# A change to a kernel

A Trainium2 kernel in raw Bass. Each change is traced through the code before it is run; then its result is given, and at the end why.

## The inputs

From the reference program:

~~~python
D_MODEL = 1024
BATCH = 1
SEQ = 128
DEPTH = 2
DEC_BATCH = 1
DEC_SEQ = 512
PAST_LEN = 128
GRID_W = 64
NORM_EPS = 1e-6
M_HEADS = 4
M_DH = 128
M_W = M_HEADS * M_DH
M_CHUNK = 64
G_HEADS = 4
G_DH = 128
G_W = G_HEADS * G_DH
G_CHUNK = 64
CONV_K = 5
A_HEADS = 8
A_KV = 2
A_DH = 64
A_GROUP = A_HEADS // A_KV
A_QW = A_HEADS * A_DH
A_KW = A_KV * A_DH
WINDOW = 128
A_BLOCK = 128
W_LEN = A_BLOCK + 2 * WINDOW
A_SCALE = A_DH ** -0.5
ROPE_BASE = 10000.0
P_HEADS = 8
P_NKEYS = 128
P_EXPERTS = P_NKEYS * P_NKEYS
P_DQ = 256
P_TOPK = 16
P_TOKBLOCK = 128
IN_SPLITS = (M_W, M_W, M_W, 2 * M_HEADS, 2 * M_HEADS, M_W,
             3 * G_W, 2 * G_HEADS, 2 * G_HEADS, G_W,
             A_QW, A_KW, A_KW, 3 * D_MODEL)
N_IN = sum(IN_SPLITS)
kernel_name = "hybrid_mlstm_gdn_swa_peer_diffusion_step"
F32 = jnp.float32
~~~

The reference program's inputs, by name, type and shape:

~~~text
x_prompt: float32 [1, 128, 1024]
x_sample: float32 [1, 512, 1024]
state_mlstm_C: float32 [1, 2, 2, 4, 128, 128]
state_mlstm_n: float32 [1, 2, 2, 4, 128]
state_mlstm_m: float32 [1, 2, 2, 4]
state_gdn_S: float32 [1, 2, 2, 4, 128, 128]
cache_attn_k: float32 [1, 2, 128, 2, 64]
cache_attn_v: float32 [1, 2, 128, 2, 64]
c: float32 [1, 1024]
c_ctx: float32 [1024]
ada_w: float32 [2, 1024, 6144]
ada_b: float32 [2, 6144]
norm1_g: float32 [2, 1024]
norm2_g: float32 [2, 1024]
w_in: float32 [2, 1024, 7968]
m_ig_b: float32 [2, 2, 4]
m_fg_b: float32 [2, 2, 4]
m_norm_g: float32 [2, 512]
g_conv_w: float32 [2, 5, 1536]
g_A_log: float32 [2, 2, 4]
g_dt_bias: float32 [2, 2, 4]
g_norm_g: float32 [2, 128]
a_qnorm_g: float32 [2, 64]
a_knorm_g: float32 [2, 64]
a_sink: float32 [2, 8]
w_br_m: float32 [2, 512, 1024]
w_br_g: float32 [2, 512, 1024]
w_br_a: float32 [2, 512, 1024]
w_out: float32 [2, 1024, 1024]
p_wq: float32 [2, 1024, 2048]
p_keys: float32 [2, 8, 2, 128, 128]
p_u: float32 [2, 16384, 1024]
p_v: float32 [2, 16384, 1024]
~~~

## The kernel

This version passes the check below. Parts that the changes do not touch are left out, as marked.

~~~python
import itertools
import math
import numpy as np
import concourse.bass as bass
from concourse import mybir
from contextlib import ExitStack, contextmanager
P = 128
DM = 1024
KD = DM // P
DEPTH = 2
NT = 5
TOK = NT * P
NH = 4
DH = 128
EPS = 1e-6
O_MQ, O_MK, O_MV, O_MI, O_MO = 0, 512, 1024, 1536, 1552
O_GQKV, O_GA, O_GZ = 2064, 3600, 3616
O_AQ, O_GATE = 4128, 4896
N_IN = 7968
AH, AKV, ADH = 8, 2, 64
A_SCALE = ADH ** -0.5
PH, PK, PTOP = 8, 128, 16
# ... lines 23 to 28 left out
COFF = {}
_o = 0
for _n, _w in _LAYOUT:
    COFF[_n] = (_o, _w)
    _o += _w
NCONST = _o
# ... lines 35 to 69 left out
    before = np.where(col >= row, 0.0, -BIG)
    after = np.where(col <= row, 0.0, -BIG)
# ... lines 72 to 76 left out
def program(nc, A, outs, scratch):
# ... lines 78 to 83 left out
    AX = mybir.AxisListType
    mm = nc.tensor.matmul
    tr = nc.tensor.transpose
    ds = bass.ds
    V, S, G = nc.vector, nc.scalar, nc.gpsimd
# ... lines 89 to 93 left out
    with top:
        def sb(scope, name, shape, dt=f32):
            return scope.enter_context(nc.sbuf_tensor(name, shape, dt))
        def sem(name):
            s = stage_scope[-1].enter_context(nc.semaphore(name))
            stage_sems.append(s)
            return s
# ... lines 101 to 109 left out
                    def _(pool):
                        pool.dma_reset()
                        for s in stage_sems:
                            pool.sem_clear(s)
                stage_scope.pop()
        pb = [top.enter_context(nc.psum_tensor(f"pb{i}", [P, 512], f32)) for i in range(8)]
        x = sb(top, "x", [P, NT, DM])
        ident = sb(top, "identity", [P, P])[:, :]
# ... lines 118 to 124 left out
        v4 = lambda a: a.rearrange("p (h s) -> p h s", h=4)
# ... lines 126 to 128 left out
        def chain(name, eng):
            if name not in chain_sem:
                chain_sem[name], chain_at[name] = sem(f"{name}_chain"), 0
            def link(ins):
                chain_at[name] += 1
                ins.then_inc(chain_sem[name], 1)
                eng.wait_ge(chain_sem[name], chain_at[name])
            return link
# ... lines 137 to 144 left out
                def _(sp):
                    sp.dma_start(ident[:, :], A["consts"][:, COFF["ident"][0]:COFF["ident"][0] + P]).then_inc(s_con, 16)
                    sp.dma_start(x[:, 0, :], A["x_prompt"][0, :, :]).then_inc(s_x, 16)
                    sp.dma_start(x[:, 1:NT, :], A["x_sample"][0, :, :].rearrange("(t p) d -> p t d", p=P)).then_inc(s_x, 16)
                    sp.wait_ge(s_con, 16)
                    sp.wait_ge(s_x, 32)
                @block.vector
                def _(dve):
                    V.memset(lbase[:, :], 0.0).then_inc(s_lb, 1)
                    dve.wait_ge(s_lb, 1)
                @block.scalar
                def _(act):
                    act.dma_start(condT[:, :, 0], A["c_ctx"].rearrange("(k p) -> p k", p=P), allow_slow_non_contiguous=True).then_inc(s_cd, 16)
                    act.dma_start(condT[:, :, 1], A["c"][0, :].rearrange("(k p) -> p k", p=P), allow_slow_non_contiguous=True).then_inc(s_cd, 16)
                    act.wait_ge(s_cd, 32)
                    S.activation(condT[:, :, :], condT[:, :, :], ACT.Silu).then_inc(s_sil, 1)
        hT = hS = con = ones = lev = levT = sel = yT = alpha = betar = cols = decbc = None
        def layer(l):
# ... lines 163 to 165 left out
            with ExitStack() as mix:
# ... lines 167 to 171 left out
                yT = {}
# ... lines 173 to 180 left out
                g_O = sb(mix, "g_O", [P, NT, 512])
# ... lines 182 to 196 left out
        def stage_modulation(l):
            ada_in = [sem(f"ada_in{k}") for k in range(KD)]
            ada_b_in, ada_done, mod_done, mod_out, s_sq, s_ms, s_rt, s_rs = [sem("ada_" + n) for n in (
                "bias_in", "product", "mod_done", "mod_out", "squared", "mean_square", "root", "rstd")]
            NCH = 4
            with ExitStack() as st:
# ... lines 203 to 207 left out
                rows = lambda n: slice(32 * n, 32 * n + 2)
                with nc.Block() as block:
                    @block.sync
                    def _(sp):
                        for k in range(KD):
                            sp.dma_start(W[:, k, :], A["ada_w"][l, k * P:(k + 1) * P, 0:NCH * 512]).then_inc(ada_in[k], 16)
                        for n in range(NCH):
                            sp.wait_ge(mod_done, n + 1)
                            sp.dma_start(modd[:, n * 512:(n + 1) * 512], mod[rows(n), :]).then_inc(mod_out, 16)
                        sp.wait_ge(mod_out, 16 * NCH)
                    @block.gpsimd
                    def _(pool):
                        for n in range(NCH):
                            pool.dma_start(bias[rows(n), :], A["ada_b"][l, None, n * 512:(n + 1) * 512].to_broadcast([2, 512])).then_inc(ada_b_in, 16)
                            if n >= 2:
                                pool.dma_start(gains[rows(n), :], A["norm1_g"][l, None, (n - 2) * 512:(n - 1) * 512].to_broadcast([2, 512])).then_inc(ada_b_in, 16)
                        pool.wait_ge(ada_b_in, 16 * (NCH + 2))
                    @block.tensor
                    def _(pe):
                        for k in range(KD):
                            pe.wait_ge(ada_in[k], 16)
                            for n in range(NCH):
                                last = mm(pb[n][rows(n), :], condT[:, k, :], W[:, k, n * 512:(n + 1) * 512], start=(k == 0), stop=(k == KD - 1))
                                if k == KD - 1:
                                    last.then_inc(ada_done, 1)
                    @block.scalar
                    def _(act):
                        for t in range(NT):
                            if t >= 2:
                                act.wait_ge(s_sq, t - 1)
                            S.activation(junk[:, t % 2, :], x[:, t, :], ACT.Square, accum_out=stats[:, 0, t:t + 1]).then_inc(s_sq, 1)
                        act.wait_ge(s_ms, 1)
                        S.activation(stats[:, 1, 0:NT], stats[:, 2, 0:NT], ACT.Sqrt).then_inc(s_rt, 1)
# ... lines 241 to 256 left out
        def norm_first(l, h, AB, proj_sems, chunks, Wb, Ws, ahead):
            s_in, s_mul, s_h, s_tr, s_evA, s_evV, con_in = [sem("nrm_" + n) for n in ("in", "mul", "h", "tr", "evA", "evV", "con_in")]
            w_in, w_hi, w_lo = proj_sems[0], proj_sems[1], proj_sems[2]
# ... lines 260 to 273 left out
                def _(pool):
                    ahead["gpsimd"](pool)
                    pool.wait_ge(w_hi, 1)
                    G.tensor_tensor(Ws[0][1][:, :, :], Wb[0][:, :, :], Ws[0][0][:, :, :], ALU.subtract).then_inc(w_lo, 1)
                @block.scalar
                def _(act):
                    act.wait_ge(w_in[0], 16)
                    S.activation(Ws[0][0][:, :, :], Wb[0][:, :, :], ACT.Copy).then_inc(w_hi, 1)
                    for t in range(NT):
                        for j in range(2):
                            act.wait_ge(s_tr, 2 * t + j + 1)
                            S.activation(hS[0][:, 4 * j:4 * j + 4, t * P:(t + 1) * P], v4(pb[2 * (t % 2) + j][:, :]), ACT.Copy).then_inc(s_evA, 1)
# ... lines 286 to 310 left out
        def gate_rows(l, scope, rowbuf):
# ... lines 312 to 341 left out
            def sync_after(sp):
                sp.wait_ge(r_mm, 4)
                for d, (r, e) in enumerate(((0, P - 1), (64, 0))):
                    sp.dma_start(new_m[0, l, d, :].rearrange("(h o) -> h o", o=1), m_[r:r + 4, e:e + 1]).then_inc(r_mout, 16)
                sp.wait_ge(r_mout, 32)
            def gpsimd(pool):
# ... lines 348 to 356 left out
                for q in range(4):
                    d, isg = q // 2, q % 2
                    for j in range(2):
# ... lines 360 to 362 left out
                        G.tensor_copy(w1[j][:, :, 32 * q:32 * q + 4], soft).then_inc(r_wc, 1)
                        G.tensor_copy(w2[j][:, :, 32 * q:32 * q + 4], other).then_inc(r_wc, 1)
            def tensor_at(pe, i):
# ... lines 366 to 376 left out
                if 16 <= i < 16 + NT:
                    t = i - 16
                    if t >= 2:
                        pe.wait_ge(r_col, t - 1)
# ... lines 381 to 387 stand in the diff
                elif i == 4:
                    act.wait_ge(r_absz, 1)
                    S.activation(e_, e_, ACT.Exp, scale=-1.0).then_inc(r_exp, 1)
# ... lines 391 to 459 left out
        CW = 256
        def weight_buffers(scope, name, n_raw=3):
            return ([sb(scope, f"{name}_W{i}", [P, KD, CW]) for i in range(n_raw)],
                    [[sb(scope, f"{name}_W{part}{i}", [P, KD, CW], f32r) for part in ("hi", "lo")] for i in range(2)])
# ... lines 464 to 467 left out
        def project(name, chunks, jobs, beside=None, nb=8, begun=None):
            beside = beside or {}
            in_, hi, lo, done, evA, evV, first_hi, first_lo, first_in = begun or project_sems(name)
# ... lines 471 to 474 left out
            def run(l, Wb, Ws):
                n_raw = len(Wb)
                with nc.Block() as block:
# ... lines 478 to 497 left out
                    def _(pool):
                        if "gpsimd" in beside:
                            beside["gpsimd"](pool)
                        for n in range(1, len(chunks)):
                            W, (Wh, Wl) = Wb[n % n_raw], Ws[n % 2]
                            pool.wait_ge(hi, n + 1 - base)
                            G.tensor_tensor(Wl[:, :, :], W[:, :, :], Wh[:, :, :], ALU.subtract).then_inc(lo, 1)
# ... lines 505 to 507 left out
                    def _(pe):
                        if "tensor" in beside:
                            beside["tensor"](pe)
                        for i, (n, kind, c, tokens, pieces, func) in enumerate(jobs):
# ... lines 512 to 515 left out
                            if i >= nb:
                                pe.wait_ge(evA if on_act[i - nb] else evV,
                                           act_before[i - nb + 1] if on_act[i - nb] else i - nb + 1 - act_before[i - nb + 1])
                            ready = (lambda k: pe.wait_ge(first_lo, k // 4 + 1) if k % 4 == 0 else None) if i == 0 and base else None
                            if kind == "rows":
                                last = product(pb[i % nb][:, 0:CW], lambda a, k: hS[a][:, k, c * P:(c + 1) * P], lambda a, k: Ws[n % 2][a][:, k, :], KD, ready)
                            else:
# ... lines 523 to 528 stand in the diff
                            act.wait_ge(in_[n % n_raw], 16 * (n // n_raw + 1 - (base if n % n_raw == 0 else 0)))
                            if n >= 2:
                                act.wait_ge(done, last_job[n - 2] + 1)
                            S.activation(Ws[n % 2][0][:, :, :], Wb[n % n_raw][:, :, :], ACT.Copy).then_inc(hi, 1)
                        if not begun:
                            for j in range(2):
                                act.wait_ge(first_in[j], 16)
                                ks = slice(4 * j, 4 * j + 4)
                                S.activation(Ws[0][0][:, ks, :], Wb[0][:, ks, :], ACT.Copy).then_inc(first_hi, 1)
                        if "scalar_first" in beside:
                            beside["scalar_first"](act)
                        for i, (n, kind, c, tokens, pieces, func) in enumerate(jobs):
                            if n + 1 < len(chunks) and (i == 0 or jobs[i - 1][0] != n):
                                weights_hi(n + 1)
                            if on_act[i]:
                                act.wait_ge(done, i + 1)
                                for out, a, b in pieces:
                                    src = pb[i % nb][:, a:b] if len(out.shape) == 2 else pb[i % nb][:, a:b].rearrange("p (h s) -> p h s", s=P)
# ... lines 547 to 553 stand in the diff
                            for j in range(2):
                                dve.wait_ge(first_hi, j + 1)
                                ks = slice(4 * j, 4 * j + 4)
                                V.tensor_tensor(Ws[0][1][:, ks, :], Wb[0][:, ks, :], Ws[0][0][:, ks, :], ALU.subtract).then_inc(first_lo, 1)
                        if "vector" in beside:
                            beside["vector"](dve, evA)
                        for i, (n, kind, c, tokens, pieces, func) in enumerate(jobs):
# ... lines 561 to 568 left out
        def stage_mlstm(l):
            ada_in = [sem(f"ada_in{b}") for b in range(4)]
            ada_b_in, ada_done, ada_sum, ada_gain, ada_out = [sem("ada_" + n) for n in ("bias_in", "product", "bias_added", "gained", "out")]
            (m_st_in, m_zero, m_kt, m_ktev, m_D, m_KQ, m_dm, m_E, m_S, m_inter, m_is, m_intra, m_num, m_kw, m_upd, m_C, m_out, m_O) = [
                sem("m_" + n) for n in ("state_in", "zeroed", "k_transposed", "k_tokens", "D", "KQ", "masked", "E", "S", "inter",
                                        "inter_scaled", "intra", "num", "k_weighted", "update", "C", "state_out", "O")]
            with ExitStack() as st:
                qk = sb(st, "m_qk", [P, 8, TOK])
                qT, kT = qk[:, 0:4, :], qk[:, 4:8, :]
# ... lines 578 to 589 left out
                with ExitStack() as wst:
                    ahead, beside = gate_rows(l, wst, rowbuf)
# ... lines 592 to 597 left out
                O = sb(st, "m_O", [P, NT, 512])
# ... lines 599 to 797 left out
        def finish_mixer(which, l, O, gate, gain, width):
            s_in, s_gg, s_sq, s_ms, s_rt, s_y, s_tr, s_ev = [sem(f"fin_{n}") for n in (
                "gain_in", "gate_gained", "squared", "mean_square", "root", "gated", "transposed", "evac")]
            with ExitStack() as st:
                sq = sb(st, f"fin_sq{which}", [P, NT * 4, DH])
                g = sb(st, f"fin_g{which}", [P, width])
                ms = sb(st, f"fin_ms{which}", [P, NT * 4])
                Oh = O[:, :, :].rearrange("p t (h e) -> p (t h) e", h=4)
                with nc.Block() as block:
                    @block.sync
                    def _(sp):
                        sp.dma_start(g[:, :], gain[l, None, :].to_broadcast([P, width])).then_inc(s_in, 16)
                    @block.scalar
                    def _(act):
                        for t in range(NT):
                            S.activation(sq[:, 4 * t:4 * t + 4, :], Oh[:, 4 * t:4 * t + 4, :], ACT.Square).then_inc(s_sq, 1)
                        act.wait_ge(s_ms, 1)
                        S.activation(ms[:, :], ms[:, :], ACT.Sqrt).then_inc(s_rt, 1)
                        for t in range(NT):
                            act.wait_ge(s_tr, t + 1)
                            S.activation(yT[which][:, :, t * P:(t + 1) * P], v4(pb[t % 2][:, :]), ACT.Copy).then_inc(s_ev, 1)
                    @block.vector
                    def _(dve):
# ... lines 821 to 825 left out
                        V.tensor_scalar(ms[:, :], ms[:, :], 1.0 / DH, EPS, ALU.mult, ALU.add).then_inc(s_ms, 1)
                        dve.wait_ge(s_rt, 1)
                        link(V.reciprocal(ms[:, :], ms[:, :]))
                        for t in range(NT):
                            dve.wait_ge(s_gg, t + 1)
                            for h in range(4):
                                hs = slice(h * DH, (h + 1) * DH)
                                last = V.scalar_tensor_tensor(out=O[:, t, hs], in0=O[:, t, hs], scalar=ms[:, 4 * t + h:4 * t + h + 1], in1=gate[:, t, hs],
                                                              op0=ALU.mult, op1=ALU.mult)
                            last.then_inc(s_y, 1)
                    @block.gpsimd
                    def _(pool):
                        pool.wait_ge(s_in, 16)
                        for t in range(NT):
                            gt_ = gate[:, t, :]
                            if width == DH:
                                G.tensor_tensor(v4(gt_), v4(gt_), g[:, None, :].to_broadcast([P, 4, DH]), ALU.mult).then_inc(s_gg, 1)
                            else:
                                G.tensor_tensor(gt_, gt_, g[:, :], ALU.mult).then_inc(s_gg, 1)
                    @block.tensor
                    def _(pe):
                        for t in range(NT):
                            pe.wait_ge(s_y, t + 1)
                            if t >= 2:
                                pe.wait_ge(s_ev, t - 1)
# ... lines 851 to 908 stand in the diff
            (a_small, a_ctx, a_sq, a_ms, a_rt, a_nrm, a_rp, a_kv, a_dup, a_trq, a_evq, a_trk, a_evk, a_sc, a_msk, a_nm, a_df, a_ex, a_es, a_pt,
             a_pe, a_pv, a_o, a_ot, a_oe) = [sem("a_" + n) for n in (
# ... lines 911 to 974 stand in the diff
                            V.tensor_tensor(X[:, AH:, :], X[:, AH:, :], gk[:, None, :].to_broadcast([P, AKV, ADH]), ALU.mult).then_inc(a_nrm, 1)
                            dve.wait_ge(a_nrm, t + 1)
                            if t > 0:
                                X4 = X.rearrange("p h (f j e) -> p h f j e", f=2, j=2)
                                Y4 = sq[:, t % 2, :].rearrange("p (h f j e) -> p h f j e", h=NQK, f=2, j=2)
                                sn = rot[:, 1, t - 1, :].rearrange("p (f j e) -> p f j e", f=2, j=2)
                                for j in range(2):
                                    link(V.tensor_tensor(Y4[:, :, :, j, :], X4[:, :, :, 1 - j, :],
# ... lines 983 to 995 stand in the diff
                                pool.wait_ge(a_rp, t)
                            src = (kc[:, 0, :] if t == NT else a[:, t, QW:QW + KVW]).rearrange("p (g e) -> p g e", g=AKV)
# ... lines 998 to 1018 stand in the diff
                    Oa = sb(sc_, "a_O", [P, 2, 512])
                    mx = sb(sc_, "a_mx", [P, 2, 4, AH])
                    lo = (0, 1, 1, 2, 3)
                    hi = (0, 2, 3, 4, 4)
                    nloc = [(hi[t] - lo[t] + 1) * P for t in range(NT)]
# ... lines 1024 to 1029 stand in the diff
                                for h in range(AH):
                                    i = 8 * t + h
                                    if i >= 4:
                                        pe.wait_ge(a_msk, i - 3)
                                    r = slice(64 * (h % 2), 64 * (h % 2) + 64)
                                    q = qT[r, h // 2, t * P:(t + 1) * P]
                                    last = mm(pb[i % 4][:, 0:nloc[t]], q, kT[r, h // 4, lo[t] * P:(hi[t] + 1) * P], start=True, stop=True)
# ... lines 1037 to 1060 left out
                            for t in range(NT):
# ... lines 1062 to 1075 left out
                                pv(t, AH - 1)
                            o_transpose(NT - 1)
                        @block.vector
                        def _(dve):
                            link = chain("dve", dve)
                            def mask(t):
# ... lines 1082 to 1087 stand in the diff
                                    if t:
                                        V.scalar_tensor_tensor(out=sc[:, b, h, 0:nk[t]], in0=pb[i % 4][:, 0:nk[t]], scalar=A_SCALE,
                                                               in1=amask[:, mask_at[t]:mask_at[t] + nk[t]], op0=ALU.mult, op1=ALU.add).then_inc(a_msk, 1)
# ... lines 1091 to 1093 left out
                                link(V.tensor_reduce(mx[:, b, 0, :], sc[:, b, :, 0:nk[t]], AX.X, ALU.max))
                                link(V.tensor_tensor(mx[:, b, 0, :], mx[:, b, 0, :], sink[:, :], ALU.max))
                                V.tensor_tensor(mx[:, b, 1, :], sink[:, :], mx[:, b, 0, :], ALU.subtract).then_inc(a_df, 1)
                                dve.wait_ge(a_df, t + 1)
                                V.tensor_scalar(mx[:, b, 0, :], mx[:, b, 0, :], -1.0, None, ALU.mult).then_inc(a_nm, 1)
                            def o_evac(t):
                                dve.wait_ge(a_ot, t + 1)
                                V.tensor_copy(yT[2][:, :, t * P:(t + 1) * P], v4(pb[7][:, :])).then_inc(a_oe, 1)
                            mask(0)
                            for t in range(NT):
# ... lines 1104 to 1112 left out
                                V.tensor_tensor(Oa[:, b, :].rearrange("p (h e) -> p h e", h=AH), pb[6][:, :].rearrange("p (h e) -> p h e", h=AH),
                                                mx[:, b, 3, :, None].to_broadcast([P, AH, ADH]), ALU.mult).then_inc(a_o, 1)
# ... lines 1115 to 1135 left out
        def stage_deltanet(l, O):
# ... lines 1137 to 1145 left out
            with ExitStack() as st:
# ... lines 1147 to 1154 left out
                with ExitStack() as cst:
# ... lines 1156 to 1170 left out
                    def conv(dve, evac):
# ... lines 1172 to 1176 left out
                        for c in range(CH):
                            dve.wait_ge(evac, 2 * c + 2)
# ... lines 1179 to 1181 left out
                            link(V.tensor_scalar(y, qkv[:, c, 0:TCONV], cw[:, c, 0:1], None, ALU.mult))
                            for j in range(1, 4):
                                link(V.scalar_tensor_tensor(out=y, in0=qkv[:, c, j:j + TCONV], scalar=cw[:, c, j:j + 1], in1=y,
# ... lines 1185 to 1191 stand in the diff
                                act.wait_ge(g_cv, c + 1)
                                S.activation(qkv[:, c, 0:P], cv[:, c % 3, 0:P], ACT.Silu)
                                S.activation(qkv[:, c, P:TOK], cv[:, c % 3, P + 2:TCONV], ACT.Silu).then_inc(g_si, 1)
                    with ExitStack() as wst:
                        project("gproj", [(A["w_in"], O_GQKV + CW * n) for n in range(6)], jobs,
                                dict(sync=load_taps, gpsimd=clear_pads, tensor=transpose_taps, vector=conv, scalar=silu))(
# ... lines 1198 to 1200 left out
                with ExitStack() as cst:
                    sq = sb(cst, "g_sq", [P, 2, TOK])
                    root = sb(cst, "g_root", [8, TOK])
# ... lines 1204 to 1206 left out
                    with nc.Block() as block:
                        @block.gpsimd
                        def _(pool):
                            link = chain("pool", pool)
                            link(G.memset(coef[:, 0:1], 1.0))
                            link(G.memset(coef[:, 1:2], EPS))
                            link(G.memset(pick[:, :], 0.0))
                            G.memset(coef[0:4, 0:1], float(DH)).then_inc(g_eps, 1)
                            G.memset(coef[0:4, 1:2], DH * EPS).then_inc(g_eps, 1)
                            G.memset(pick[:, 7:8], 1.0).then_inc(g_eps, 1)
# ... lines 1217 to 1267 left out
                qT = lambda h, c: qkv[:, h, c * P:(c + 1) * P]
                kT = lambda h, c: qkv[:, 4 + h, c * P:(c + 1) * P]
# ... lines 1270 to 1272 left out
                with ExitStack() as sc:
                    buf = lambda n: [sb(sc, f"g_{n}{d}", [P, 512]) for d in both]
                    EX, AM, AtW, Tv, Tt, QE, kb, vb, kd, it = [buf(n) for n in ("EX", "AM", "AtW", "Tv", "Tt", "QE", "kb", "vb", "kd", "it")]
# ... lines 1276 to 1283 left out
                        def _(sp):
                            for d in both:
                                sp.dma_start(v4(St[1][d][:, :]), A["state_gdn_S"][0, l, d, :, :, :].rearrange("h d e -> d h e")).then_inc(g_st_in, 16)
                            sp.wait_ge(g_S, 2)
                            for d in both:
                                sp.dma_start(new_S[0, l, d, :, :, :].rearrange("h d e -> d h e"), v4(St[0][d][:, :])).then_inc(g_out, 16)
                            sp.wait_ge(g_out, 32)
# ... lines 1291 to 1834 left out
                        def q_evac(i):
                            act.wait_ge(x_q, i + 1)
                            if i >= 1:
                                act.wait_ge(x_s, i)
                            S.activation(qT[:, :, :], pb[4 + i % 2][:, 0:2 * P].rearrange("p (c s) -> p c s", c=2), ACT.Copy).then_inc(x_qe, 1)
# ... lines 1840 to 1955 left out
                kT = sb(st, "kT", [P, 2 * PH, PK])
# ... lines 1957 to 1963 left out
                def _(sp):
                    sp.dma_start(y_prompt[0, :, :], x[:, 0, :]).then_inc(y_out, 16)
                    sp.dma_start(y_sample[0, :, :].rearrange("(t p) d -> p t d", p=P), x[:, 1:NT, :]).then_inc(y_out, 16)
                    sp.wait_ge(y_out, 32)
# ... lines 1968 to 1977 left out
def kernel(**inputs):
# ... lines 1979 to 1982 left out
    for name in _INS:
        a = np.ascontiguousarray(inputs[name])
        arrays[f"in_{name}"] = a
        args[name] = nc.dram_tensor(f"in_{name}", a.shape, mybir.dt.from_np(a.dtype), kind="ExternalInput").ap()
    arrays["in_consts"] = constants()
    args["consts"] = nc.dram_tensor("in_consts", (P, NCONST), mybir.dt.float32, kind="ExternalInput").ap()
# ... lines 1989 to 1994 left out
~~~

## The check

Each version is built for the chip and then run in the instruction-level simulator with its race detector on. The run must end, and the outputs must be finite and agree with the reference within bounds. A version can fail by a data race, a semaphore race, a deadlock, NaN or inf, wrong values, a read of memory that it has not written, or a refusal by the build. The simulator fills memory that was never written with NaN and refuses most reads of bytes that still belong to an earlier tile.

## Change 1, to the kernel above

~~~diff
--- before.py
+++ after.py
@@ -381,7 +381,7 @@
                     for j, a in enumerate((AI, WK, EM, SG)):
                         last = tr(pb[5 + t % 2][:, j * P:(j + 1) * P], a[:, t * P:(t + 1) * P], ident)
                     last.then_inc(r_tr, 1)
-            def scalar(act, i):
+            def scalar(act, i, evA):
                 if i == 0:
                     act.wait_ge(r_small, 16 * 10)
                     S.activation(sc2[:, 1:2], small[:, 2:3], ACT.Exp).then_inc(r_ea, 1)
@@ -523,6 +523,8 @@
                                 o, w = tokens
                                 last = product(pb[i % nb][:, 0:w], lambda a, k: Ws[n % 2][a][:, k, c * P:(c + 1) * P], lambda a, k: hS[a][:, k, o:o + w], KD, ready)
                             last.then_inc(done, 1)
+                        if "tensor_end" in beside:
+                            beside["tensor_end"](pe)
                     @block.scalar
                     def _(act):
                         def weights_hi(n):
@@ -547,7 +549,9 @@
                                     last = S.activation(out, src, ACT.Copy, scale=func) if isinstance(func, float) else S.activation(out, src, func)
                                 last.then_inc(evA, 1)
                             if "scalar" in beside:
-                                beside["scalar"](act, i)
+                                beside["scalar"](act, i, evA)
+                        if "scalar_end" in beside:
+                            beside["scalar_end"](act)
                     @block.vector
                     def _(dve):
                         if not begun:
@@ -851,58 +855,6 @@
                             for h in range(4):
                                 last = tr(pb[t % 2][:, h * P:(h + 1) * P], O[:, t, h * P:(h + 1) * P], ident)
                             last.then_inc(s_tr, 1)
-        def finish_beside(l, scope, O, gate, evacuated):
-            s_in, s_gg, s_sq, s_ms, s_rt, s_y, s_tr, s_ev = [sem(f"fin_{n}") for n in (
-                "gain_in", "gate_gained", "squared", "mean_square", "root", "gated", "transposed", "evac")]
-            sq = sb(scope, "fin_sq1", [P, NT * 4, DH])
-            g = sb(scope, "fin_g1", [P, DH])
-            ms = sb(scope, "fin_ms1", [P, NT * 4])
-            Oh = O[:, :, :].rearrange("p t (h e) -> p (t h) e", h=4)
-            TR_AT, EV_AT = 16, 16
-            def sync(sp):
-                sp.dma_start(g[:, :], A["g_norm_g"][l, None, :].to_broadcast([P, DH])).then_inc(s_in, 16)
-            def scalar_first(act):
-                for t in range(NT):
-                    S.activation(sq[:, 4 * t:4 * t + 4, :], Oh[:, 4 * t:4 * t + 4, :], ACT.Square).then_inc(s_sq, 1)
-                act.wait_ge(s_ms, 1)
-                S.activation(ms[:, :], ms[:, :], ACT.Sqrt).then_inc(s_rt, 1)
-            def scalar(act, i):
-                if EV_AT <= i < EV_AT + NT:
-                    t = i - EV_AT
-                    act.wait_ge(s_tr, t + 1)
-                    S.activation(yT[1][:, :, t * P:(t + 1) * P], v4(pb[6 + t % 2][:, :]), ACT.Copy).then_inc(s_ev, 1)
-            def vector(dve, evA):
-                link = chain("dve", dve)
-                for t in range(NT):
-                    dve.wait_ge(s_sq, t + 1)
-                    last = V.tensor_reduce(ms[:, 4 * t:4 * t + 4], sq[:, 4 * t:4 * t + 4, :], AX.X, ALU.add)
-                link(last)
-                V.tensor_scalar(ms[:, :], ms[:, :], 1.0 / DH, EPS, ALU.mult, ALU.add).then_inc(s_ms, 1)
-                dve.wait_ge(s_rt, 1)
-                link(V.reciprocal(ms[:, :], ms[:, :]))
-                for t in range(NT):
-                    dve.wait_ge(s_gg, t + 1)
-                    for h in range(4):
-                        hs = slice(h * DH, (h + 1) * DH)
-                        last = V.scalar_tensor_tensor(out=O[:, t, hs], in0=O[:, t, hs], scalar=ms[:, 4 * t + h:4 * t + h + 1], in1=gate[:, t, hs],
-                                                      op0=ALU.mult, op1=ALU.mult)
-                    last.then_inc(s_y, 1)
-            def gpsimd_after(pool, n, evA):
-                if n == 2:
-                    pool.wait_ge(s_in, 16)
-                    for t in range(NT):
-                        pool.wait_ge(evA, evacuated(t))
-                        G.tensor_tensor(v4(gate[:, t, :]), v4(gate[:, t, :]), g[:, None, :].to_broadcast([P, 4, DH]), ALU.mult).then_inc(s_gg, 1)
-            def tensor_at(pe, i):
-                if TR_AT <= i < TR_AT + NT:
-                    t = i - TR_AT
-                    pe.wait_ge(s_y, t + 1)
-                    if t >= 2:
-                        pe.wait_ge(s_ev, t - 1)
-                    for h in range(4):
-                        last = tr(pb[6 + t % 2][:, h * P:(h + 1) * P], O[:, t, h * P:(h + 1) * P], ident)
-                    last.then_inc(s_tr, 1)
-            return dict(sync=sync, scalar_first=scalar_first, scalar=scalar, vector=vector, gpsimd_after=gpsimd_after, tensor_at=tensor_at)
         QW, KVW = AH * ADH, AKV * ADH
         NQK = AH + AKV
         def stage_attention(l, g_O):
@@ -911,64 +863,89 @@
                 "small_in", "ctx_in", "squared", "mean_square", "root", "normed", "rotated", "kv_out", "k_doubled", "q_transposed", "q_evac",
                 "k_transposed", "k_evac", "scores", "masked", "neg_max", "sink_diff", "exp", "exp_sink", "p_transposed", "p_evac", "pv", "o",
                 "o_transposed", "o_evac")]
+            s_in, s_gg, s_sq, s_ms, s_rt, s_y, s_tr, s_ev, a_mask_in = [sem(n) for n in (
+                "fin_gain_in", "fin_gate_gained", "fin_squared", "fin_mean_square", "fin_root", "fin_gated", "fin_transposed", "fin_evac", "a_mask_in")]
             with ExitStack() as st:
                 a = sb(st, "a_qkv", [P, NT, QW + 2 * KVW])
-                with ExitStack() as wst:
-                    gz = sb(wst, "g_z", [P, NT, 512])
-                    beside = finish_beside(l, wst, g_O, gz, lambda t: NT + t + 1)
-                    project("zaproj", [(A["w_in"], O_GZ + CW * n) for n in range(2)] + [(A["w_in"], O_AQ + CW * n) for n in range(3)],
-                            [(n, "rows", t, None, [(gz[:, t, CW * n:CW * n + CW], 0, CW)], ACT.Silu) for n in range(2) for t in range(NT)] +
-                            [(2 + n, "rows", t, None, [(a[:, t, CW * n:CW * n + CW], 0, CW)], 1.0) for n in range(3) for t in range(NT)], beside, 6)(
-                                l, *weight_buffers(wst, "a", 2))
-                rot = sb(st, "a_rot", [P, 2, 4, ADH])
-                amask = sb(st, "a_mask", [P, 512 + 384])
                 gq = sb(st, "a_gq", [P, ADH])
                 gk = sb(st, "a_gk", [P, ADH])
                 sink = sb(st, "a_sinks", [P, AH])
                 kc = sb(st, "a_kc", [P, 2, KVW])
-                sq = sb(st, "a_sq", [P, 2, NQK * ADH])
                 ms = sb(st, "a_ms", [P, NT, NQK])
-                kd = sb(st, "a_kd", [P, NT + 1, AKV, 2, ADH])
                 qT = sb(st, "a_qT", [P, AH // 2, TOK])
                 kT = sb(st, "a_kT", [P, AKV, TOK + P])
-                with nc.Block() as block:
-                    @block.sync
-                    def _(sp):
-                        sp.dma_start(gq[:, :], A["a_qnorm_g"][l, None, :].to_broadcast([P, ADH])).then_inc(a_small, 16)
-                        sp.dma_start(gk[:, :], A["a_knorm_g"][l, None, :].to_broadcast([P, ADH])).then_inc(a_small, 16)
-                        sp.dma_start(sink[:, :], A["a_sink"][l, None, :].to_broadcast([P, AH])).then_inc(a_small, 16)
+                yflat = yT[1][:, :, :].rearrange("p h s -> p (h s)")
+                sq = yflat[:, 0:2 * NQK * ADH].rearrange("p (b n) -> p b n", b=2)
+                rot = yflat[:, 2 * NQK * ADH:2 * NQK * ADH + 8 * ADH].rearrange("p (j t e) -> p j t e", j=2, t=4)
+                with ExitStack() as wst:
+                    kd = sb(wst, "a_kd", [P, NT + 1, AKV, 2, ADH])
+                    gz = sb(wst, "g_z", [P, NT, 512])
+                    fg = sb(wst, "fin_g1", [P, DH])
+                    fms = sb(wst, "fin_ms1", [P, NT * 4])
+                    fsq = qT[:, :, :].rearrange("p j s -> p (j s)").rearrange("p (h e) -> p h e", e=DH)
+                    Oh = g_O[:, :, :].rearrange("p t (h e) -> p (t h) e", h=4)
+                    Z_AT = 3 * NT
+                    ROOT_AT = Z_AT
+                    TURN_AT = (Z_AT + 4, Z_AT + 6, Z_AT + 7, Z_AT + 9)
+                    def gpsimd(pool):
+                        pool.dma_start(kc[:, 0, :], A["cache_attn_k"][0, l, :, :, :].rearrange("t h d -> t (h d)")).then_inc(a_ctx, 16)
+                        pool.dma_start(kc[:, 1, :], A["cache_attn_v"][0, l, :, :, :].rearrange("t h d -> t (h d)")).then_inc(a_ctx, 16)
+                        pool.dma_start(gq[:, :], A["a_qnorm_g"][l, None, :].to_broadcast([P, ADH])).then_inc(a_small, 16)
+                        pool.dma_start(gk[:, :], A["a_knorm_g"][l, None, :].to_broadcast([P, ADH])).then_inc(a_small, 16)
+                        pool.dma_start(sink[:, :], A["a_sink"][l, None, :].to_broadcast([P, AH])).then_inc(a_small, 16)
                         for j, n in enumerate(("cos", "sin")):
-                            sp.dma_start(rot[:, j, :, :].rearrange("p t e -> p (t e)"), A["consts"][:, COFF[n][0]:COFF[n][0] + 256]).then_inc(a_small, 16)
-                        sp.dma_start(amask[:, :], A["consts"][:, COFF["amask"][0]:COFF["amask"][0] + 896]).then_inc(a_small, 16)
-                        sp.dma_start(kc[:, 0, :], A["cache_attn_k"][0, l, :, :, :].rearrange("t h d -> t (h d)")).then_inc(a_ctx, 16)
-                        sp.dma_start(kc[:, 1, :], A["cache_attn_v"][0, l, :, :, :].rearrange("t h d -> t (h d)")).then_inc(a_ctx, 16)
+                            pool.dma_start(rot[:, j, :, :].rearrange("p t e -> p (t e)"), A["consts"][:, COFF[n][0]:COFF[n][0] + 256]).then_inc(a_small, 16)
+                        pool.dma_start(fg[:, :], A["g_norm_g"][l, None, :].to_broadcast([P, DH])).then_inc(s_in, 16)
+                    def sync_after(sp):
                         sp.wait_ge(a_nrm, 1)
                         sp.dma_start(new_k[0, l, :, :, :].rearrange("t h d -> t (h d)"), a[:, 0, QW:QW + KVW]).then_inc(a_kv, 16)
                         sp.dma_start(new_v[0, l, :, :, :].rearrange("t h d -> t (h d)"), a[:, 0, QW + KVW:]).then_inc(a_kv, 16)
                         sp.wait_ge(a_kv, 32)
-                    @block.scalar
-                    def _(act):
-                        for t in range(NT):
+                    def q_evac(act, t):
+                        act.wait_ge(a_trq, t + 1)
+                        S.activation(qT[:, :, t * P:(t + 1) * P], v4(pb[4 + t % 2][:, :]), ACT.Copy).then_inc(a_evq, 1)
+                    def scalar(act, i, evA):
+                        if i == 0:
+                            for t in range(NT):
+                                S.activation(fsq[:, 4 * t:4 * t + 4, :], Oh[:, 4 * t:4 * t + 4, :], ACT.Square).then_inc(s_sq, 1)
+                        if 2 * NT <= i < Z_AT:
+                            t = i - 2 * NT
+                            act.wait_ge(evA, i + 1)
                             if t >= 2:
                                 act.wait_ge(a_ms, t - 1)
                             S.activation(sq[:, t % 2, :], a[:, t, 0:NQK * ADH], ACT.Square).then_inc(a_sq, 1)
-                        act.wait_ge(a_ms, NT + 1)
-                        S.activation(ms[:, :, :], ms[:, :, :], ACT.Sqrt).then_inc(a_rt, 1)
+                        if i == ROOT_AT:
+                            act.wait_ge(s_ms, 1)
+                            S.activation(fms[:, :], fms[:, :], ACT.Sqrt).then_inc(s_rt, 1)
+                            act.wait_ge(a_ms, NT + 1)
+                            S.activation(ms[:, :, :], ms[:, :, :], ACT.Sqrt).then_inc(a_rt, 1)
+                        for t, at in enumerate(TURN_AT):
+                            if i == at:
+                                q_evac(act, t)
+                    def scalar_end(act):
+                        q_evac(act, NT - 1)
+                        act.wait_ge(a_rp, NT - 1)
                         for t in range(NT):
-                            act.wait_ge(a_trq, t + 1)
-                            S.activation(qT[:, :, t * P:(t + 1) * P], v4(pb[t % 2][:, :]), ACT.Copy).then_inc(a_evq, 1)
-                    @block.vector
-                    def _(dve):
+                            act.wait_ge(s_tr, t + 1)
+                            S.activation(yT[1][:, :, t * P:(t + 1) * P], v4(pb[t % 4][:, :]), ACT.Copy).then_inc(s_ev, 1)
+                    def vector(dve, evA):
                         link = chain("dve", dve)
+                        for t in range(NT):
+                            dve.wait_ge(s_sq, t + 1)
+                            last = V.tensor_reduce(fms[:, 4 * t:4 * t + 4], fsq[:, 4 * t:4 * t + 4, :], AX.X, ALU.add)
+                        link(last)
+                        V.tensor_scalar(fms[:, :], fms[:, :], 1.0 / DH, EPS, ALU.mult, ALU.add).then_inc(s_ms, 1)
                         for t in range(NT):
                             dve.wait_ge(a_sq, t + 1)
                             V.tensor_reduce(ms[:, t, :], sq[:, t % 2, :].rearrange("p (h e) -> p h e", h=NQK), AX.X, ALU.add).then_inc(a_ms, 1)
                         dve.wait_ge(a_ms, NT)
                         V.tensor_scalar(ms[:, :, :], ms[:, :, :], 1.0 / ADH, EPS, ALU.mult, ALU.add).then_inc(a_ms, 1)
+                        dve.wait_ge(s_rt, 1)
+                        V.reciprocal(fms[:, :], fms[:, :])
                         dve.wait_ge(a_rt, 1)
                         link(V.reciprocal(ms[:, :, :], ms[:, :, :]))
-                        dve.wait_ge(a_small, 96)
-                        for t in range(NT):
+                        dve.wait_ge(a_small, 80)
+                        def normed(t):
                             X = a[:, t, 0:NQK * ADH].rearrange("p (h e) -> p h e", h=NQK)
                             link(V.tensor_tensor(X, X, ms[:, t, :, None].to_broadcast([P, NQK, ADH]), ALU.mult))
                             V.tensor_tensor(X[:, 0:AH, :], X[:, 0:AH, :], gq[:, None, :].to_broadcast([P, AH, ADH]), ALU.mult)
@@ -983,13 +960,32 @@
                                                          sn[:, None, :, j, :].to_broadcast([P, NQK, 2, 16]), ALU.mult))
                                 link(V.tensor_tensor(X, X, rot[:, 0, t - 1, None, :].to_broadcast([P, NQK, ADH]), ALU.mult))
                                 V.tensor_tensor(a[:, t, 0:NQK * ADH], a[:, t, 0:NQK * ADH], sq[:, t % 2, :], ALU.add).then_inc(a_rp, 1)
-                        for t in range(NT + 1):
-                            dve.wait_ge(a_trk, t + 1)
-                            V.tensor_copy(kT[:, :, t * P:(t + 1) * P], pb[2 + t % 2][:, 0:2 * P].rearrange("p (g s) -> p g s", g=AKV)).then_inc(a_evk, 1)
-                    @block.gpsimd
-                    def _(pool):
-                        pool.wait_ge(a_ctx, 32)
-                        for t in [NT] + list(range(NT)):
+                        def k_evac(n):
+                            t = NT if n == 0 else n - 1
+                            dve.wait_ge(a_trk, n + 1)
+                            V.tensor_copy(kT[:, :, t * P:(t + 1) * P], pb[6][:, 2 * P * (n % 2):2 * P * (n % 2) + 2 * P].rearrange("p (g s) -> p g s", g=AKV)).then_inc(a_evk, 1)
+                        def gated(t):
+                            dve.wait_ge(s_gg, t + 1)
+                            for h in range(4):
+                                hs = slice(h * DH, (h + 1) * DH)
+                                last = V.scalar_tensor_tensor(out=g_O[:, t, hs], in0=g_O[:, t, hs], scalar=fms[:, 4 * t + h:4 * t + h + 1], in1=gz[:, t, hs],
+                                                              op0=ALU.mult, op1=ALU.mult)
+                            last.then_inc(s_y, 1)
+                        normed(0)
+                        normed(1)
+                        normed(2)
+                        k_evac(0)
+                        k_evac(1)
+                        normed(3)
+                        k_evac(2)
+                        normed(4)
+                        k_evac(3)
+                        for t in range(NT):
+                            gated(t)
+                        k_evac(4)
+                        k_evac(5)
+                    def gpsimd_after(pool, n, evA):
+                        def doubled(t):
                             if t == 0:
                                 pool.wait_ge(a_nrm, 1)
                             elif t < NT:
@@ -998,21 +994,63 @@
                             for j in range(2):
                                 last = G.tensor_copy(kd[:, t, :, j, :], src)
                             last.then_inc(a_dup, 1)
-                    @block.tensor
-                    def _(pe):
-                        for t in range(NT + 1):
-                            pe.wait_ge(a_dup, NT + 1 if t == NT else t + 2)
-                            if t < NT:
-                                if t >= 2:
-                                    pe.wait_ge(a_evq, t - 1)
-                                for j in range(4):
-                                    last = tr(pb[t % 2][:, j * P:(j + 1) * P], a[:, t, j * P:(j + 1) * P], ident)
-                                last.then_inc(a_trq, 1)
-                            if t >= 2:
-                                pe.wait_ge(a_evk, t - 1)
-                            for g in range(AKV):
-                                last = tr(pb[2 + t % 2][:, g * P:(g + 1) * P], kd[:, t, g, :, :].rearrange("p j e -> p (j e)"), ident)
-                            last.then_inc(a_trk, 1)
+                        def gained(t):
+                            pool.wait_ge(evA, Z_AT + NT + t + 1)
+                            G.tensor_tensor(v4(gz[:, t, :]), v4(gz[:, t, :]), fg[:, None, :].to_broadcast([P, 4, DH]), ALU.mult).then_inc(s_gg, 1)
+                        if n == 4:
+                            pool.wait_ge(a_ctx, 32)
+                            pool.wait_ge(s_in, 16)
+                            doubled(NT)
+                            doubled(0)
+                            doubled(1)
+                            doubled(2)
+                            gained(0)
+                            doubled(3)
+                            gained(1)
+                            gained(2)
+                            doubled(4)
+                            gained(3)
+                            gained(4)
+                    def k_turn(pe, n):
+                        t = NT if n == 0 else n - 1
+                        pe.wait_ge(a_dup, n + 1)
+                        if n >= 2:
+                            pe.wait_ge(a_evk, n - 1)
+                        for g in range(AKV):
+                            last = tr(pb[6][:, (2 * (n % 2) + g) * P:(2 * (n % 2) + g + 1) * P], kd[:, t, g, :, :].rearrange("p j e -> p (j e)"), ident)
+                        last.then_inc(a_trk, 1)
+                    def q_turn(pe, t):
+                        pe.wait_ge(a_rp if t else a_nrm, t if t else 1)
+                        if t >= 2:
+                            pe.wait_ge(a_evq, t - 1)
+                        for j in range(4):
+                            last = tr(pb[4 + t % 2][:, j * P:(j + 1) * P], a[:, t, j * P:(j + 1) * P], ident)
+                        last.then_inc(a_trq, 1)
+                    def tensor_at(pe, i):
+                        for t, at in enumerate(TURN_AT):
+                            if i == at:
+                                q_turn(pe, t)
+                                if t == 0:
+                                    k_turn(pe, 0)
+                                k_turn(pe, t + 1)
+                    def tensor_end(pe):
+                        q_turn(pe, NT - 1)
+                        k_turn(pe, NT)
+                        for t in range(NT):
+                            pe.wait_ge(s_y, t + 1)
+                            if t == 4:
+                                pe.wait_ge(s_ev, 1)
+                            for h in range(4):
+                                last = tr(pb[t % 4][:, h * P:(h + 1) * P], g_O[:, t, h * P:(h + 1) * P], ident)
+                            last.then_inc(s_tr, 1)
+                    beside = dict(gpsimd=gpsimd, sync_after=sync_after, scalar=scalar, scalar_end=scalar_end, vector=vector, gpsimd_after=gpsimd_after,
+                                  tensor_at=tensor_at, tensor_end=tensor_end)
+                    columns = (2, 0, 1)
+                    project("zaproj", [(A["w_in"], O_AQ + CW * n) for n in columns] + [(A["w_in"], O_GZ + CW * n) for n in range(2)],
+                            [(j, "rows", t, None, [(a[:, t, CW * n:CW * n + CW], 0, CW)], 1.0) for j, n in enumerate(columns) for t in range(NT)] +
+                            [(3 + n, "rows", t, None, [(gz[:, t, CW * n:CW * n + CW], 0, CW)], ACT.Silu) for n in range(2) for t in range(NT)], beside, 4)(
+                                l, *weight_buffers(wst, "a", 2))
+                amask = sb(st, "a_mask", [P, 512 + 384])
                 with ExitStack() as sc_:
                     sc = sb(sc_, "a_sc", [P, 2, AH, 512])
                     pT = sb(sc_, "a_pT", [P, 2, 512])
@@ -1024,6 +1062,10 @@
                     nk = [nloc[t] + (P if t else 0) for t in range(NT)]
                     mask_at = (None, P, 0, 0, 512)
                     with nc.Block() as block:
+                        @block.sync
+                        def _(sp):
+                            sp.dma_start(amask[:, :], A["consts"][:, COFF["amask"][0]:COFF["amask"][0] + 896]).then_inc(a_mask_in, 16)
+                            sp.wait_ge(a_mask_in, 16)
                         @block.tensor
                         def _(pe):
                             def scores(t):
@@ -1082,6 +1124,8 @@
                                 b = t % 2
                                 if t >= 2:
                                     dve.wait_ge(a_pt, 8 * (t - 1))
+                                if t == 1:
+                                    dve.wait_ge(a_mask_in, 16)
                                 for h in range(AH):
                                     i = 8 * t + h
                                     dve.wait_ge(a_sc, i + 1)
@@ -1185,7 +1229,7 @@
                                                             op0=ALU.mult, op1=ALU.add))
                             V.scalar_tensor_tensor(out=y, in0=qkv[:, c, 4:4 + TCONV], scalar=cw[:, c, 4:5], in1=y,
                                                    op0=ALU.mult, op1=ALU.add).then_inc(g_cv, 1)
-                    def silu(act, job):
+                    def silu(act, job, evA):
                         last_job = job == 2 * CH - 1
                         if job % 2 and job >= 5:
                             for c in range(job // 2 - 2, CH if last_job else job // 2 - 1):
~~~

### Trace

1. The diff in its order.
   - `scalar(act, i, evA)` in `gate_rows` and `silu(act, job, evA)`: signature only.
   - `project`: hooks `tensor_end`, `scalar_end`; `scalar` now receives `evA`.
   - `finish_beside` removed; its work moves into `stage_attention` with nine new semaphores.
   - `stage_attention`: the norm, rope and transposes run beside the projection. `sq` and `rot` alias `yT[1]`; `fsq` aliases `qT`. Banks: project 0-3 (nb=4), q turns 4/5, k turns 6 halves, final turns 0-3.
   - `amask` is loaded in the later block under `a_mask_in`; `mask(1)` waits for it.

2. Shapes. `yT[1]` is read as `[:, :, t*P:...]` with four heads, so the flat size is 4*640 = 2560 floats. `sq` takes 2*10*64 = 1280; `rot` takes 8*64 = 512, to 1792. `fsq`: `qT` is 4*640 = 2560 = 20*128, which matches `NT*4` by `DH`. `rot[:, j, :, :]` rearranged to 256 columns fits.

3. Job order. Jobs 0-4 are column 2 (a 512:768), 5-9 column 0, 10-14 column 1, 15-24 z. Job 10+t completes all of `a[:, t]`. Scalar at i=10+t waits `evA >= i+1`. Are all evacuations on ACT? `on_act` is left out. The removed code waited `evacuated(t) = NT+t+1` for z rows with Silu, and its z jobs came first, so it is consistent with all "rows" jobs on ACT, at least up to job 9; scale 1.0 jobs came later. If 1.0 jobs went to DVE, the vector hook's loop would run after `beside["vector"]`, and `evA` could not reach 11. The new `vector` hook waits for `a_sq`, which needs jobs 10-14. Whether `on_act` sends float jobs to ACT stands in lines left out; the ACT branch does handle `isinstance(func, float)`, so floats can go there. The count rests on their going there.

4. ACT against the hook order at i=0: the squares of `g_O` into `fsq` need no wait, since `g_O` comes from an earlier block. At i=10, 11, 12: sq t=2 waits `a_ms >= 1`. DVE makes `a_ms` after `a_sq`. Before that DVE reduces `fsq` with `s_sq` 1..5, all given at i=0. No cycle.

5. i=15: ACT evacuates job 15 first, then waits `s_ms`, takes the root, then `a_ms >= 6`: five reduces plus the scale. Fine. DVE waits `s_rt`, `V.reciprocal(fms)` with no link, then waits `a_rt`, a linked reciprocal of `ms`. Is `fms` ordered before `gated`? The linked instruction is a later one on the same strict-FIFO DVE, and many chain waits follow; the Trainium skill says (VectorE page) that one intervening DVE op or the semaphore removes the stale read. The old code's `last` reduce was linked only at the last of five, so the same FIFO completion is relied on with a wait on a later op. It closes.

6. ms reads: `dve.wait_ge(a_ms, NT)` precedes the scale. Are `a_ms` increments single-engine? Yes, DVE. `s_ms` one increment.

7. `qT` as `fsq`: q_evac(0) at i=19 writes `qT`. DVE's reduces of `fsq` must be done: q_evac waits `a_trq`, from PE after `a_nrm`, from DVE after the linked `last`. Closed.

8. `sq` and `rot` in `yT[1]`. First writers: `rot` by Pool DMA at the start; earlier users of `yT[1]`? Allocated in the layer; block ends separate stages. DVE reads `rot` after `a_small >= 80`: DMAs gq, gk, sink, cos, sin = 5*16 = 80. Complete. Final writes in `scalar_end` wait `a_rp >= 4`; `a_rp` t=1..4, so 4 means normed(4) has finished reading `sq` and `rot`. Y4 write into `sq[:, t%2]` by DVE: ACT's squares all ended before `a_rt`, and the reduces are covered by DVE's own wait for `a_ms >= NT`. Normed(t=3) writes `sq[1]` after t=1's add read it, in DVE order with links. Closed. ACT reading `sq`? None.

9. `a_rt` and X: ACT squares read `a[:, t, 0:640]`; DVE writes X after. Sync's new_k DMA waits `a_nrm >= 1`. It reads K columns 512:640 of t=0, which are final at normed(0), and V columns 640:768 by job 0, before. The DMA is ordered transitively through ACT evacuation, `a_sq`, DVE. The end wait is 32. `sync_after` runs after the weights issue; the last weights need raw buffers free, n_raw=2, not dependent on it.

10. PE turns. TURN_AT = 19, 21, 22, 24. PE at i=19: is `tensor_at` before or after the product? Lines left out; in either case test progress. q_turn(0) waits `a_nrm >= 1`, which needs `a_rt` from ACT at i=15, so PE must have done job 15; yes. k_turn(0) waits `a_dup >= 1`, k_turn(1) `a_dup >= 2`. `doubled` runs in `gpsimd_after` with n == 4.

11. When does Pool reach n=4? After waiting `hi >= 5-base` and issuing the low subtraction. `weights_hi(4)` is issued by ACT at the first job with chunk n=3, i=15 (`jobs[i-1][0] != n`, n+1=4), before evacuation of job 15. It waits `done >= last_job[2]+1 = 15`. Then ACT continues. So Pool's `hi` arrives at about i=15. The lo wait on done[2] may be present too. Pool reaches n=4 without PE at 19. For n=4 the loop is `range(1, len(chunks))`, five chunks, so n=4 exists. Then `doubled(NT), doubled(0)` waits `a_nrm`, fine; `doubled(1)` waits `a_rp >= 1`; `doubled(2)` `a_rp >= 2`; DVE: normed(0..2) precede any k_evac. `gained(0)` waits `evA >= 21`: job 20 evacuated.

12. Does job 20 get done? PE at 19 needs dup 2: given before gained(0). ACT i=19: q_evac(0) waits `a_trq` 1, from PE's turn at i=19. If `tensor_at` follows job 19's product or precedes it, PE gets there without ACT beyond: job 19 needs bank of job 15 free, evA 16, given. PE at 21: q_turn(1) `a_rp >= 1`; k_turn(2) waits `a_dup >= 3` (doubled(1)) and `a_evk >= 1`: DVE k_evac(0) follows normed(2). Fine. PE at 22: q_turn(2) waits `a_rp >= 2`, `a_evq >= 1` (ACT i=19); k_turn(3) waits `a_dup >= 4` (doubled(2)) and `a_evk >= 2`, k_evac(1) before normed(3). Good.

13. PE at 24: q_turn(3) `a_rp >= 3`, `a_evq >= 2` (ACT i=21). k_turn(4) waits `a_dup >= 5` = doubled(3), after gained(0), which needs evA 21; ACT i=20 needs job 20 done, given. `a_evk >= 3`: k_evac(2) after normed(3). Fine. PE end: q_turn(4) `a_rp >= 4`: normed(4) follows k_evac(2), which waits `a_trk` 3 (k_turn(2) at PE 22's predecessor, 21). `a_evq >= 3` at ACT i=22. k_turn(5): `a_dup >= 6` = doubled(4), after gained(1), gained(2), needing evA 23; ACT 22's turn done by PE at 22. `a_evk >= 4`: k_evac(3) waits `a_trk` 4 from 22. Good.

14. DVE gated(0..4) needs `s_gg` 1..5, needing evA 25: ACT i=24 evacuates before q_evac(3); job 24 must be done, before or after PE's turn at 24, no cycle. But k_evac(4) follows gated(4); PE at 24 k_turn(4) needs only evk 3. PE end k_turn(5) needs evk 4. PE then waits `s_y`. Closed.

15. Banks at the end: q turns 4/5, k bank 6. Is bank 6 shared by PE writing one half while DVE reads the other? k_turn(n) waits only `a_evk >= n-1`, so k_turn(1) (right half, columns 256:512) may run while k_evac(0) reads columns 0:256 of the same bank. The PSUM page says any two engines in one bank × quadrant at once collide, disjoint columns included. k_turn(0) then raises `a_trk` 1; DVE k_evac(0) waits `a_trk >= 1`; k_turn(1) immediately follows on PE, waiting only `a_dup >= 2`.

16. Does anything order those? DVE's k_evac(0) comes after normed(2); PE's k_turn(1) needs doubled(0), after `a_nrm` 1. No wait by PE for `a_evk` 1 and none by DVE for `a_trk` 2. Later: k_turn(2) waits evk 1, while k_evac(1) may read half 1 as k_turn(2) writes half 0: `a_trk` 2 is met, `a_evk` 1 is met, both free. Nothing orders them. By contrast the old code used banks 2 and 3 for alternation. So a same-bank PE write against DVE read is unordered.

17. Final turns: PE t=0..3 to banks 0-3 after jobs 21-24, bank of job 21 being 1, job 24 bank 0. Turn t=0 waits `s_y` 1, hence `s_gg` 1, evA 21 only. Does bank 0 (job 24) have its evacuation done? `gated(0)` comes after k_evac(3), and `s_y` 1 needs only gg 1. But PE's own q_turn(4) waits `a_evq >= 3`, ACT i=22. So job 24's evacuation from bank 0 by ACT at i=24 is not proven done: k_turn(5) needs `a_dup` 6, evA 23. `s_y >= 1` adds evA 21. ACT at i=23 and i=24: no wait covers evA 24 or 25 for banks 3 and 0. PE turn 0 writes bank 0 with evA proven only to 23, while job 24's Silu may still be reading pb[0]. That is a second unordered access, a true overwrite of the same bytes. For bank 3 (job 23), turn 3 waits `s_y` 4, evA 24: ordered.

18. Weighing. Waits make progress, counts agree, aliases close. The job 24 bank 0 overwrite and the bank 6 halves are both unordered pairs. A race detector reports missing order whatever the timing, so the forecast is a data race, with bank 6 met first. The left-out lines (`on_act`, the place of `tensor_at`) do not add a wait between PE and these reads.

Verdict before the run: it fails with a data race (chance of passing: 10 in 100).

### Result

The version failed with a data race.

~~~text
PsumBankConflict: PSUM bank conflict (core 0): DVE READ(pb6) and the earlier PE WRITE(pb6) both use PSUM bank 6, partitions 0-31, and nothing orders them: the earlier instruction is PE instruction #3685 and engine DVE is only synchronized with PE instructions through #3683.
Prior Instruction I-7262 :  PE Matmult out=[dt.float32@pb6_set+384:[[512, 128], [1, 128]]] in=[dt.float32@identity_set:[[128, 128], [1, 128]], dt.float32@a_kd_set+128:[[1536, 128], [1, 128]]] start_tensor_calc=True stop_tensor_calc=True is_transpose=True tile_size=(128, 128) tile_position=(0, 0)  update:S[a_k_transposed]++1
Current Instruction I-7660 : DVE TensorCopy wait:S[a_k_transposed]>=1 out=[dt.float32@a_kT_set+640:[[1536, 128], [768, 2], [1, 128]]] in=[dt.float32@pb6_set:[[512, 128], [1, 256]]]  update:S[a_k_evac]++1
~~~

## Trying a fix

Step 15 found it: PE #3685 is `k_turn(1)`'s second transpose (`pb6_set+384`); `k_evac(0)`, waiting `a_k_transposed>=1`, covers only #3683. Successive turns need separate banks; bank 7 is free. Step 17's bank 0 overlap needs a PE wait on `a_evq`.

~~~diff
--- before.py
+++ after.py
@@ -964,5 +964,5 @@
                             t = NT if n == 0 else n - 1
                             dve.wait_ge(a_trk, n + 1)
-                            V.tensor_copy(kT[:, :, t * P:(t + 1) * P], pb[6][:, 2 * P * (n % 2):2 * P * (n % 2) + 2 * P].rearrange("p (g s) -> p g s", g=AKV)).then_inc(a_evk, 1)
+                            V.tensor_copy(kT[:, :, t * P:(t + 1) * P], pb[6 + n % 2][:, 0:2 * P].rearrange("p (g s) -> p g s", g=AKV)).then_inc(a_evk, 1)
                         def gated(t):
                             dve.wait_ge(s_gg, t + 1)
@@ -1018,5 +1018,5 @@
                             pe.wait_ge(a_evk, n - 1)
                         for g in range(AKV):
-                            last = tr(pb[6][:, (2 * (n % 2) + g) * P:(2 * (n % 2) + g + 1) * P], kd[:, t, g, :, :].rearrange("p j e -> p (j e)"), ident)
+                            last = tr(pb[6 + n % 2][:, g * P:(g + 1) * P], kd[:, t, g, :, :].rearrange("p j e -> p (j e)"), ident)
                         last.then_inc(a_trk, 1)
                     def q_turn(pe, t):
@@ -1037,4 +1037,5 @@
                         q_turn(pe, NT - 1)
                         k_turn(pe, NT)
+                        pe.wait_ge(a_evq, NT - 1)
                         for t in range(NT):
                             pe.wait_ge(s_y, t + 1)
~~~

With banks 6 and 7 alternating, `a_evk >= n - 1` frees exactly the bank that turn n rewrites. The fourth `a_evq` increment comes from `q_evac(3)`, which ACT runs after evacuating job 24, so bank 0 is free; its turn was issued earlier on PE, so no cycle arises. No SBUF is added. The remaining risk is a use of bank 7 in left-out lines, or a further race hidden behind the first. A pass is likely. Chance of passing: 85 in 100.

The patched version passed the check.

The pass confirms that the patched version completes and agrees with the reference; it was not run on a chip. The alternating banks cure the reported fault and keep the overlap. The `a_evq` wait was not tested alone, and it holds every final turn until `q_evac(3)`. "needs a PE wait on `a_evq`" is too strong: waiting for `s_y` 5 before turn 0 would also order it. "Successive turns need separate banks" is too strong as well: one bank would do if turn n waited for `a_evk` n, so that each turn followed the read of the one before. "bank 7 is free" likely holds, but rests on left-out lines.

## Why change 1 failed

The deciding rule is the Trainium skill's PSUM page: two engines on one bank × quadrant collide even at disjoint columns. The checker applies it. Before the change `pb[2 + t % 2]` gave successive k turns separate banks.

A chip can be harmed (not run). If DVE has finished `normed(2)` when `k_turn(0)` completes, `k_evac(0)` may read bank 6 while `k_turn(1)` writes it. `k_turn(2)` and `k_evac(1)` are unordered in the same way, since `a_evk` 1 covers only `k_evac(0)`. How often either pair overlaps is not shown.

The trace in hindsight. Steps 15 and 16 decided it and hold.

One false phrase: step 17, "no wait covers evA 24 or 25 for banks 3 and 0". Turn 3 waits `s_y` 4, hence `s_gg` 4, hence `evA` 24, as the step's own end says. Turn 0 on bank 0 lacks `evA` 25, so that second fault stands by the code. No run reported it, since the first run stopped at bank 6 and the patched version already had the added wait.

Steps 3, 9, 10, 11 and 12 leaned on left-out lines (`on_act`, hook placement). The pass of the patched version bears out their progress in the simulator.

To carry over. When alternating transposes are packed into halves of one PSUM bank instead of two banks, check that every PE write to either half is ordered with every other engine's read of the other half; disjoint columns do not separate them.
